# A change to a kernel

A Trainium2 kernel in raw Bass. Each change is traced through the code before it is run; then its result is given, and at the end why.

## The inputs

From the reference program:

~~~python
D_MODEL = 1024
BATCH = 1
SEQ = 128
DEPTH = 1
DEC_BATCH = 1
DEC_SEQ = 512
PAST_LEN = 128
GRID_W = 64
EPS = 1e-6
FOURIER_GROUPS = 8
FOURIER_GROUP_DIM = 128
FOURIER_DIM = FOURIER_GROUPS * FOURIER_GROUP_DIM
D_INNER = 2 * D_MODEL
HEAD_DIM = 64
N_HEADS = D_INNER // HEAD_DIM
N_GROUPS = 4
HEADS_PER_GROUP = N_HEADS // N_GROUPS
D_STATE = 128
GN = N_GROUPS * D_STATE
CONV_DIM = D_INNER + 2 * GN
CONV_W = 5
CHUNK = 128
COL_Z = FOURIER_DIM
COL_XBC = COL_Z + D_INNER
COL_DT = COL_XBC + CONV_DIM
COL_GATE = COL_DT + 2 * N_HEADS
D_IN_PROJ = COL_GATE + 2 * D_MODEL
PEER_HEADS = 8
N_KEYS = 128
N_EXPERTS = N_KEYS * N_KEYS
D_KEY = 256
HALF_KEY = D_KEY // 2
TOPK = 16
TOKEN_BLOCK = 128
kernel_name = 'hybrid_fnet_ssd_peer_diffusion_step'
_drawn_inputs = setup_inputs
def setup_inputs(seed: int = 0) -> dict:
    key = jax.random.key(seed)
    ks = jax.random.split(key, 32)
    f32 = jnp.float32
    nrm = lambda k, shape, s: jax.random.normal(k, shape, f32) * s
    dt0 = jnp.exp(jax.random.uniform(ks[14], (DEPTH, 2, N_HEADS), f32, np.log(1e-3), np.log(1e-1)))
    return {
        'x_prompt': nrm(ks[0], (BATCH, SEQ, D_MODEL), 1.0),
        'x_sample': nrm(ks[1], (DEC_BATCH, DEC_SEQ, D_MODEL), 1.0),
        'state_ssd': nrm(ks[2], (DEC_BATCH, DEPTH, 2, N_HEADS, HEAD_DIM, D_STATE), 0.1),
        'c': nrm(ks[3], (DEC_BATCH, D_MODEL), 1.0),
        'c_ctx': nrm(ks[4], (D_MODEL,), 1.0),
        'w_ada': nrm(ks[5], (DEPTH, D_MODEL, 6 * D_MODEL), 0.3 * D_MODEL ** -0.5),
        'b_ada': nrm(ks[6], (DEPTH, 6 * D_MODEL), 0.02),
        'norm_mix_pre': 1.0 + nrm(ks[7], (DEPTH, D_MODEL), 0.02),
        'norm_mix_post': 1.0 + nrm(ks[8], (DEPTH, D_MODEL), 0.02),
        'norm_ffn_pre': 1.0 + nrm(ks[9], (DEPTH, D_MODEL), 0.02),
        'norm_ffn_post': 1.0 + nrm(ks[10], (DEPTH, D_MODEL), 0.02),
        'w_in': nrm(ks[11], (DEPTH, D_MODEL, D_IN_PROJ), D_MODEL ** -0.5),
        'w_conv': nrm(ks[12], (DEPTH, CONV_W, CONV_DIM), CONV_W ** -0.5),
        'b_conv': nrm(ks[13], (DEPTH, CONV_DIM), 0.02),
        'a_log': jnp.log(jax.random.uniform(ks[15], (DEPTH, 2, N_HEADS), f32, 1.0, 16.0)),
        'dt_bias': dt0 + jnp.log(-jnp.expm1(-dt0)),
        'd_skip': 1.0 + nrm(ks[16], (DEPTH, 2, N_HEADS), 0.1),
        'ssd_norm': 1.0 + nrm(ks[17], (DEPTH, D_INNER), 0.02),
        'w_fourier': nrm(ks[18], (DEPTH, FOURIER_DIM, D_MODEL), FOURIER_DIM ** -0.5),
        'w_ssd_out': nrm(ks[19], (DEPTH, D_INNER, D_MODEL), D_INNER ** -0.5),
        'w_out': nrm(ks[20], (DEPTH, D_MODEL, D_MODEL), D_MODEL ** -0.5),
        'peer_query': nrm(ks[21], (DEPTH, D_MODEL, PEER_HEADS * D_KEY), D_MODEL ** -0.5),
        'peer_sub_keys': nrm(ks[22], (DEPTH, PEER_HEADS, 2, N_KEYS, HALF_KEY), HALF_KEY ** -0.5),
        'peer_u': nrm(ks[23], (DEPTH, N_EXPERTS, D_MODEL), D_MODEL ** -0.5),
        'peer_v': nrm(ks[24], (DEPTH, N_EXPERTS, D_MODEL), D_MODEL ** -0.5),
    }
def setup_inputs(seed=0):
    import zlib
    import numpy as np
    out = dict(_drawn_inputs(seed))
    spreads = {}
    factors = {'state_ssd': 3.555,
     'norm_mix_post': 4.766,
     'norm_ffn_post': 8.0,
     'd_skip': 2.868,
     'ssd_norm': 4.597}
    for name, (base, spread) in spreads.items():
        noise = np.random.default_rng([zlib.crc32(name.encode()), seed]).standard_normal(out[name].shape)
        drawn = base * np.exp(spread * noise) if base else spread * noise
        out[name] = __import__('jax').numpy.asarray(drawn.astype(out[name].dtype))
    for name, factor in factors.items():
        out[name] = (out[name] * factor).astype(out[name].dtype)
    return out
~~~

## The kernel

This version passes the check below. Parts that the changes do not touch are left out, as marked.

~~~python
from contextlib import ExitStack, contextmanager
import numpy as np
import concourse.bass as bass
from concourse import mybir
from concourse.bass import ds
F32 = mybir.dt.float32
BF16 = mybir.dt.bfloat16
U32 = mybir.dt.uint32
I32 = mybir.dt.int32
ACT = mybir.ActivationFunctionType
ALU = mybir.AluOpType
AX = mybir.AxisListType
P = 128
D = 1024
# ... lines 15 to 28 left out
PH, TOPK, NKEY = 8, 16, 128
# ... lines 30 to 33 left out
NS = NT * PH
# ... lines 35 to 77 left out
def query_unit(half, pair):
    return half + 2 * pair if half < 2 else 2 * half + pair
# ... lines 80 to 83 left out
CSTEPS = PH * TOPK + LEAD
# ... lines 85 to 88 left out
def gates_before():
    at, done, s = {}, 0, 0
    places = [(name, i) for name in WITH if name[:2] != "WO" for i in range(4)]
    for name, i in places + [(name, i) for i in range(4) for name in ("WO0", "WO1")]:
        at[name, i] = []
        while done >= TOPK * (s + 1):
# ... lines 95 to 99 left out
PICKS = PH * TOPK
APART, WHOLE = (1, 2), (3, 4)
GATHERED = 3 * PICKS
APART_LEAD = 40
V_ROWS, U_ROWS, LATE_ROWS = (0, 1, 2, 3), (4, 5, 6, 7), (6, 7, 8, 9)
def row_slot(kind, k):
    j = k - PICKS
    if kind == "u":
        if j < 0:
            return U_ROWS[k % 4]
# ... lines 110 to 115 stand in the diff
def turns(slots):
    seen, number, before = {}, [], []
    for k, slot in enumerate(slots):
        before.append(seen.get(slot, (0, None))[1])
        seen[slot] = (seen.get(slot, (0, None))[0] + 1, k)
        number.append(seen[slot][0])
    return number, before
ROW_TURN, ROW_BEFORE = turns([row_slot(kind, k) for kind, k in ROW_ORDER])
ROW_NUMBER = {row: n for n, row in enumerate(ROW_ORDER)}
ASTEPS = 2 * PICKS + APART_LEAD
# ... lines 126 to 128 left out
APART_TOP_AT = {16 * n - 9: n for n in range(3, 2 * PH)}
# ... lines 130 to 132 left out
UNIT = 4
# ... lines 134 to 137 left out
FIRST_ORDER = list(range(0, 32)) + list(range(56, 64)) + list(range(32, 56))
SECOND_ORDER = list(range(HALF))
# ... lines 140 to 150 left out
START_1 = sum(APART_BESIDE) + APART_EARLY
START_BETWEEN = START_1 + sum(APART_BUILD)
START_LAST = START_BETWEEN + APART_BETWEEN
def gates_of_apart():
    at = {}
    for n in range(2 * PH):
# ... lines 157 to 159 left out
        elif step < START_BETWEEN:
            where = ("build", (step - START_1) * UNITS // sum(APART_BUILD))
# ... lines 162 to 165 left out
        at.setdefault(where, []).append(PH + n)
    return at
APART_GATES = gates_of_apart()
GROUPS, IN_GROUP = 8, 2 * P // 8
# ... lines 170 to 172 left out
    at = {}
# ... lines 174 to 178 left out
NORM_STEP = max(PICKS + APART_LEAD, START_LAST)
NORM_TOPS = PH + min(n for j, n in APART_TOP_AT.items() if j > NORM_STEP)
# ... lines 181 to 183 left out
COPY_AT = {u + 1: i for u, i in BESIDE.items()}
# ... lines 185 to 189 left out
def loaded(n):
    slot, turn = n % 2, n // 2
    extra = 0
    if slot == 1 and n >= JOB_XBC:
# ... lines 194 to 207 left out
        start, before = self.n, self.marks
# ... lines 209 to 213 left out
def layer_kernel(nc, a, outs):
    y_out, st_out = outs
    with ExitStack() as ctx:
# ... lines 217 to 220 left out
        bank = [ctx.enter_context(nc.psum_tensor(f"bank{i}", [P, 512], F32)) for i in range(8)]
        shp = sb("shape_consts", [P, 7, P])
        sel = sb("sel_sb", [P, HEADS])
        ident, tri, ones = shp[:, 0, :], [shp[:, 1, :], shp[:, 2, :]], shp[:, 3, :]
# ... lines 225 to 240 left out
        iota16 = sb("iota16", [P, TOPK], BF16)
        KB = 256
        arena = sb("arena", [P, 200 * KB])
        def at(kb, n):
            o = int(kb * KB)
            assert o + n <= 200 * KB, (kb, n)
            return arena[:, o:o + n]
# ... lines 248 to 320 left out
        score_w = at(76, 2 * 16 * P).rearrange("p (t n) -> p t n", t=2)
        score_a = [at(kb, 2 * P) for kb in (*range(142, 150), *range(158, 162), 127.25, 128.25, 129.25, 130.25)]
        rowbuf = [at(kb, D) for kb in (166, 170, 174, 186, 92, 96, 190, 194, 110, 114)]
        pv_c, pv_a = at(135.25, D), [at(16, D), at(178, D)]
        tables_c = [at(125.75 + 0.5 * i, PICKS) for i in range(3)]
# ... lines 326 to 331 stand in the diff
        staged = [at(20 + 8 * i, HALF * IN_GROUP).rearrange("p (i t) -> p i t", i=HALF) for i in range(2)]
        gates_in = [at(131.25 + 4 * i, GROUPS * CHUNK * IN_GROUP).rearrange("p (g i t) -> p g i t", g=GROUPS, i=CHUNK)
                    for i in range(2)]
        blocks = [at(20 + 4 * i, D) for i in range(NSLOT)]
        Aw = at(44, HALF * 2 * P).rearrange("p (i t) -> p i t", i=HALF)
        def entries(which, n, count=1):
            first = PICKS
            got = tables_c[which][:, n:n + count] if n < first else tables_a[which][:, n - first:n - first + count]
            return got.bitcast(I32) if which == 0 else got
        IDX, DTAB, WTAB = range(3)
# ... lines 342 to 344 left out
        eq = at(122, 256).bitcast(BF16).rearrange("p (k n) -> p k n", n=TOPK)
        small = at(124, 12 * 32).rearrange("p (i n) -> p i n", i=12)
        v16, pick = small[:, 0], small[:, 1]
        i16, i16f = small[:, 2].bitcast(U32), small[:, 3, 0:TOPK].bitcast(BF16)
        tv, tp = small[:, 4, 0:TOPK], small[:, 4, TOPK:].bitcast(U32)
        tij, tijf = small[:, 5].bitcast(U32), small[:, 6, 0:TOPK].bitcast(BF16)
        dots = [small[:, 7, 0:TOPK], small[:, 11, 0:TOPK]]
        ge, ex = small[:, 7, TOPK:], small[:, 8, 0:TOPK]
        esum, erec = small[:, 9, 0:1], small[:, 9, 1:2]
        pstat = small[:, 10].rearrange("p (w i) -> p w i", w=8)
        esum_a, sums_w = small[:, 11, TOPK:], small[:, 8, TOPK:]
        iota = shp[:, 6, :]
        S = {}
        def s(name):
            if name not in S:
                S[name] = sem(name)
            return S[name]
        NAMES = ("consts_in x_in pos_in w_free tm_full tm_free tr_full tr_free cond_ready ada_rows ada_done coef_ready "
                 "identb_ready x_ready ssq1 var1 std1 xn_ready wdt_in dt_full nega v_ready softp dA_ready cs_full "
                 "tmc_ready exps_ready tabs_ready ch_full ch_free conv_done silu_done cb_full cb_done h0_in "
                 "xd_ready st_full st_free cst_out eb_ready dAg_ready e_full e_done m_done yo_full y_full csb_ready csT_full csT_ready "
# ... lines 366 to 372 stand in the diff
        w_in = [sem("w_slot0_in"), sem("w_slot1_in")]
        row_in = [sem(f"row_slot{i}_in") for i in range(10)]
        staged_out = [sem(f"staged_slot{i}_out") for i in range(2)]
        gates_sem = [sem(f"gates_slot{i}_in") for i in range(2)]
# ... lines 377 to 386 left out
        def _(sp):
            for nm in ("cst_out",):
                sp.nop().then_inc(s(nm), 16)
# ... lines 390 to 394 left out
            def load(n, src, cols, first=False, k=KT, off=0):
                if not first:
                    wait_alone(sp, s("w_free"), n - 1)
                dst = ring[n % 2 if isinstance(n, int) else load.slot]
                dst = dst.rearrange("p (k c) -> p k c", k=k)[:, :, off:off + cols]
                sp.dma_start(dst, src).then_inc(w_in[n % 2 if isinstance(n, int) else load.slot], 16)
# ... lines 401 to 405 left out
            with sp.Fori(1, NT) as i:
                for load.slot in range(2):
                    load(i * 2 + load.slot, wada[:, :, ds(i * 1024 + 512 * load.slot, 512)], 512)
# ... lines 409 to 413 left out
            def load_group(g):
                load.slot = 0
                load(g * 2 + JOB_XBC, win[:, :, ds(g * GC + COL_X, GC)], GC)
                load.slot = 1
# ... lines 418 to 534 left out
            sp.wait_ge(s("out_done"), 16 * NT)
            sp.wait_ge(s("cst_out"), NG * 32 + 16)
        @block.tensor
        def _(pe):
            for nm in ("y_full",):
                pe.nop().then_inc(s(nm), 1)
            mm = nc.tensor.matmul
# ... lines 542 to 545 left out
            def ada_rows(n, slot, first=False):
                pe.wait_ge(w_in[slot], (n - slot) * 8 + 16)
# ... lines 548 to 575 left out
            def xbc_tile(g, i, thirds=(0, 1, 2)):
# ... lines 577 to 585 left out
                for k in ks:
                    mm(bank[2][:, :], w[:, k, c0:c0 + P], hT[:, k, P:TOK], start=(k == 0), stop=(k == KT - 1),
                       skip_group_check=True)
# ... lines 589 to 594 left out
                if i == 3 or i == 5:
                    pe.wait_ge(s("ch_full"), g * 6 + i + 1)
                    pe.nop().then_inc(s("w_free"), 1)
# ... lines 598 to 610 left out
            mm(bank[0][:, 0:320], ones, dA.rearrange("p t h -> p (t h)"), start=True, stop=True).then_inc(s("cs_full"), 1)
            pe.wait_ge(s("identb_ready"), 1)
            def fourier_tile(q):
# ... lines 614 to 625 left out
                if t == NT - 1:
                    pe.wait_ge(s("tm_full"), q + 1)
                    pe.nop().then_inc(s("w_free"), 1)
            def scan_group(g, overlap):
# ... lines 630 to 646 left out
                for k, (d, c) in enumerate(STATES):
# ... lines 648 to 652 left out
                    mm(bank[k % 2][:, :], Btok[:, c, :], xd[:, k, :], start=True, stop=True).then_inc(s("st_full"), 1)
# ... lines 654 to 735 left out
            def over_positions(f):
# ... lines 737 to 740 left out
                half = Us[f // 4]
# ... lines 742 to 841 left out
            def out_of_tile(t):
                for j in range(2):
# ... lines 844 to 847 left out
                    for k in range(KT):
                        last = mm(bank[q % 5][:, :], rows_of(k), w[:, k, :], start=(k == 0), stop=(k == KT - 1))
# ... lines 850 to 861 left out
            def queries(half, pair):
                n = query_unit(half, pair)
                if half % 4 == 0 and pair == 0:
                    need(JOB["l", f"Q{half // 4}"])
                if n >= 4:
                    pe.wait_ge(s("fq_out"), n - 3)
                w = ring[JOB["l", f"Q{half // 4}"] % 2].rearrange("p (k c) -> p k c", k=KT)
                c0 = half % 4 * P
                for k in range(KT):
                    last = mm(bank[n % 4][:, 0:2 * P], w[:, k, c0:c0 + P], h2Tp[1 - pair][:, k, :],
                              start=(k == 0), stop=(k == KT - 1))
                last.then_inc(s("fq_full"), 1)
            def scores(h):
                for pair in range(2):
# ... lines 876 to 878 left out
                    for t in range(2):
                        for i in range(2):
                            last = mm(bank[4 + (2 * h + pair) % 4][:, (2 * t + i) * P:(2 * t + i + 1) * P],
# ... lines 882 to 893 left out
            for half in range(2, 2 * PH):
                queries(half, 0)
                queries(half, 1)
                if half % 2 == 0:
                    scores(half // 2 - 1)
            scores(PH - 1)
            def s_block(i):
# ... lines 901 to 905 left out
                for k in range(KT):
                    last = mm(bank[4 + n % 2][:, 0:2 * P], ut[:, k, :], h2Tp[1][:, k, :], start=(k == 0), stop=(k == KT - 1))
                last.then_inc(s("s_full"), 1)
            def turn_tables():
                pe.wait_ge(s("gw_done"), 1)
                for w, table in enumerate((ij_w[0], ij_w[1], d_w)):
                    for t in range(2):
                        last = nc.tensor.transpose(bank[6 + w // 2][:, (2 * w + t) % 4 * P:((2 * w + t) % 4 + 1) * P],
                                                   table[:, t, :], ident)
                last.then_inc(s("tw_full"), 1)
            def build_unit(u):
                pe.wait_ge(s("ihot_done"), u + 1)
                pe.wait_ge(s("jhot_done"), u + 1)
                if u >= 6:
                    pe.wait_ge(s("gs_staged"), u - 5)
                for t in range(UNIT):
                    last = mm(bank[GATE_BANKS[u % 6]][:, P * t:P * t + P], hot_j[u % HOTS][:, t, :],
                              hot_i[u % HOTS][:, t, :], start=True, stop=True)
                last.then_inc(s("g_full"), 1)
            def v_block(i):
# ... lines 926 to 930 left out
                for t in range(2):
                    for half in range(2):
                        last = mm(bank[2 * t + half][:, :], Aw[:, i % HALF, t * P:t * P + P], v[:, 512 * half:512 * half + 512],
                                  start=(i == 0), stop=(i == NKEY - 1), skip_group_check=True)
                last.then_inc(s("av_done"), 1)
            pe.wait_ge(s("fs_out"), 2 * PH)
# ... lines 937 to 940 left out
            pe.wait_ge(s("tw_out"), 1)
            for u in range(UNITS):
                build_unit(u)
            pe.wait_ge(s("g_done"), UNITS)
            pe.wait_ge(s("gs_staged"), UNITS)
            for i in SECOND_ORDER:
                v_block(i)
# ... lines 948 to 953 stand in the diff
            ch = Chain(act, s("act"))
            act.wait_ge(s("consts_in"), 16 * len(CONSTS))
            A(cond[:], cond[:], ACT.Silu).then_inc(s("cond_ready"), 1)
            A(hrow[:, 0, :], hrow[:, 0, :], ACT.Exp).then_inc(s("nega"), 1)
            def take_ada(n):
                act.wait_ge(s("w_free"), n + 1)
                A(adar[0:2, 512 * n:512 * n + 512], bank[n % 2][0:2, :], ACT.Copy).then_inc(s("ada_rows"), 1)
# ... lines 961 to 980 left out
            def into_cin(g, i):
# ... lines 982 to 984 left out
                A(cin[:, i % 2, 2:130], bank[3][:, 0:P], ACT.Copy)
                A(cin[:, i % 2, 134:646], bank[2][:, :], ACT.Copy).then_inc(s("ch_free"), 1)
# ... lines 987 to 999 left out
            def take_fourier(q):
# ... lines 1001 to 1004 left out
                A(Us[j][:, t, :], bank[2 + q % 2][:, :], ACT.Copy).then_inc(s("tm_free"), 1)
            def scan_exps(g, overlap):
# ... lines 1007 to 1015 left out
                A(cbT[:, 0:4, :], bank[4][:, :].rearrange("p (t c) -> p t c", t=4), ACT.Copy)
                A(cbT[:, 4, :], bank[7][:, 0:P], ACT.Copy).then_inc(s("cb_done"), 1)
# ... lines 1018 to 1083 left out
            def gates(item):
                act.wait_ge(s("u_used"), (item + 1) * TOPK)
# ... lines 1086 to 1090 left out
                if item:
                    act.wait_ge(s("w_done"), item)
                A(ex, entries(DTAB, item * TOPK, TOPK), ACT.Exp, accum_out=esum)
                A(ge, dots[item % 2], ACT.Gelu_apprx_tanh).then_inc(s("ge_done"), 1)
# ... lines 1095 to 1098 left out
            def turned(u, dst, j):
                act.wait_ge(s("tr_full"), u + 1)
                for i in range(4):
                    last = A(dst[:, i, :], bank[5 + u % 2][:, i * P:(i + 1) * P], ACT.Copy,
                             scale=ssdn[:, 4 * j + i:4 * j + i + 1])
# ... lines 1104 to 1109 left out
            def take_turned(u, dst):
                act.wait_ge(s("tr_full"), u + 1)
                A(dst, bank[5 + u % 2][:, :].rearrange("p (k t) -> p k t", k=4), ACT.Copy).then_inc(s("tr_free"), 1)
            def take_rows(u, kinds, who):
                for kind in kinds:
                    for h in range(2):
                        act.wait_ge(s("row_full"), u + 1)
                        A(rows[kind][who][:, 512 * h:512 * h + 512], bank[6 + h][:, :], ACT.Copy).then_inc(s("row_free"), 1)
# ... lines 1118 to 1120 left out
            def take_odd(f):
# ... lines 1122 to 1124 left out
                A(odds[f % 2], bank[f % 2][:, EVEN:LAT], ACT.Copy).then_inc(s("d2_act"), 1)
            for f in range(KT):
# ... lines 1127 to 1129 left out
                A(Pq[:, f % 2, 0:LAT], bank[5 + f % 2][:, :], ACT.Copy).then_inc(s("d1_act"), 1)
# ... lines 1131 to 1164 left out
            for j in range(4):
                act.wait_ge(s("ch_full"), 6 * NG + j + 1)
                A(qTc[:, 4 * j:4 * j + 4, :], bank[j % 2][:, :].rearrange("p (i t) -> p i t", i=4),
                  ACT.Copy).then_inc(s("ch_free"), 1)
            for u in range(4):
                act.wait_ge(s("sc_full"), u + 1)
                A(score_c[:, 512 * u:512 * u + 512], bank[(2, 3, 4, 7)[u]][:, :], ACT.Copy).then_inc(s("sc_free"), 1)
# ... lines 1172 to 1189 left out
            act.wait_ge(s("topk_done"), PH)
# ... lines 1191 to 1202 left out
            def take_h2(n):
                t = WO_ORDER[n]
                for h in range(2):
                    u = T_HL + 2 * n + h
                    act.wait_ge(s("tr_full"), u + 1)
                    A(h2Tp[t // 2 - (t % 2 == 0)][:, 4 * h:4 * h + 4, (t + 1) % 2 * P:((t + 1) % 2 + 1) * P],
                      bank[5 + u % 2][:, :].rearrange("p (k t) -> p k t", k=4), ACT.Copy).then_inc(s("tr_free"), 1)
# ... lines 1210 to 1223 left out
            def take_queries(half, pairs=(0, 1)):
                for pair in pairs:
                    n = query_unit(half, pair)
# ... lines 1227 to 1229 left out
                    A(qTl[n % 8], bank[n % 4][:, 0:2 * P], ACT.Copy).then_inc(s("fq_out"), 1)
            def take_scores(h):
                act.wait_ge(s("fs_full"), 2 * h + 1)
                A(score_w[:, :, 256 * h:256 * h + 256], bank[4 + (2 * h) % 4][:, :].rearrange("p (t n) -> p t n", t=2),
                  ACT.Copy).then_inc(s("fs_out"), 1)
                act.wait_ge(s("fs_full"), 2 * h + 2)
                for t in range(2):
                    last = A(score_a[PH * t + h], bank[4 + (2 * h + 1) % 4][:, 256 * t:256 * t + 256], ACT.Copy)
                last.then_inc(s("fs_out"), 1)
            def tile_norm(n, src, out):
                ch(A(out, src, ACT.Square, accum_out=pstat[:, n, 0:1]))
                A(pstat[:, n, 1:2], pstat[:, n, 0:1], ACT.Sqrt, bias=eps[:], scale=1.0 / D).then_inc(s("pv_done"), 1)
            yv = y_out.rearrange("(t p) c -> p t c", p=P)
            def store(t, turn):
                act.wait_ge(s("out_ready"), turn)
                nc.scalar.dma_start(yv[:, t, :], x1(t)).then_inc(s("out_done"), 16)
            late = list(range(GATES_DONE, PH))
# ... lines 1247 to 1251 left out
            for half in range(2, 2 * PH):
                take_queries(half)
                if half % 2 == 0:
                    take_scores(half // 2 - 1)
                if half == 8:
                    for item in late:
                        gates(item)
            take_scores(PH - 1)
            def take_s(n, i):
# ... lines 1261 to 1263 left out
                elif i == 32:
                    act.wait_ge(s("topw_done"), 2 * PH)
                elif i == 48:
                    act.wait_ge(s("u_used"), PICKS + 30)
                A(Aw[:, i % HALF, :], bank[4 + n % 2][:, 0:2 * P], ACT.Gelu_apprx_tanh).then_inc(s("s_out"), 1)
            for n, i in enumerate(FIRST_ORDER):
                take_s(n, i)
                if n == 20:
                    act.wait_ge(s("vc_used"), PICKS)
# ... lines 1273 to 1275 left out
                if n == 44:
                    act.wait_ge(s("topw_done"), 2 * PH)
                    A(d_w, d_w, ACT.Exp).then_inc(s("ew_done"), 1)
                for item in APART_GATES.get(("first", n), []):
                    gates(item)
                if n == 53:
                    act.wait_ge(s("tw_full"), 1)
                    A(turned_w[:, 0:2, :], bank[6][:, :].rearrange("p (w t) -> p w t", w=2), ACT.Copy)
                    A(turned_w[:, 2, :], bank[7][:, 0:2 * P], ACT.Copy).then_inc(s("tw_out"), 1)
            act.wait_ge(s("tw_out"), 1)
            def take_gates(u):
# ... lines 1287 to 1290 left out
                A(staged[u * UNIT // IN_GROUP % 2][:, :, first:first + UNIT],
                  bank[GATE_BANKS[u % 6]][:, :].rearrange("p (t i) -> p i t", t=UNIT)[:, HALF:, :],
                  ACT.Copy).then_inc(s("gs_staged"), 1)
            def weigh_i(u):
                act.wait_ge(s("ieq_done"), u + 1)
                for t in range(UNIT):
                    one = hot_i[u % HOTS][:, t, :]
                    last = A(one, one, ACT.Copy, scale=turned_w[:, 2, UNIT * u + t:UNIT * u + t + 1])
                last.then_inc(s("ihot_done"), 1)
            for u in range(HOTS):
                weigh_i(u)
            for u in range(UNITS):
                take_gates(u)
                if u + HOTS < UNITS:
                    weigh_i(u + HOTS)
                for item in APART_GATES.get(("build", u), []):
                    gates(item)
            for n, i in enumerate(SECOND_ORDER):
# ... lines 1309 to 1322 stand in the diff
                for half in range(2):
                    last = A(scratch[:, 512 * half:512 * half + 512], bank[2 * t + half][:, :], ACT.Square,
                             accum_out=pstat[:, 3 + t, 2 * half:2 * half + 1])
                last.then_inc(s("act"), 1)
                act.wait_ge(s("act"), ch.n + t + 1)
                A(pstat[:, 3 + t, 1:2], pstat[:, 3 + t, 0:1], ACT.Identity, bias=pstat[:, 3 + t, 2:3]).then_inc(s("pv_done"), 1)
            for t in range(2):
                act.wait_ge(s("pv_done"), 3 + t)
# ... lines 1331 to 1337 stand in the diff
        @block.gpsimd
        def _(pool):
            TT = nc.gpsimd.tensor_tensor
            with pool.Fori(0, NG) as g:
                x8 = [xtok[:, c, :].rearrange("p (r w) -> p r w", r=HG) for c in range(NT)]
# ... lines 1343 to 1362 left out
                    decay_dt(2 * c)
                    decay_dt(2 * c + 1)
                    x_skip(c)
            def row_free(kind, k):
# ... lines 1367 to 1373 stand in the diff
                nc.gpsimd.indirect_dma_start(
                    rowbuf[slot], None, a["peer_u"],
                    bass.IndirectOffsetOnAxis(ap=entries(IDX, k), axis=0)).then_inc(row_in[slot], 16)
            def v_row(k):
                row_free("v", k)
                slot = row_slot("v", k)
                nc.gpsimd.indirect_dma_start(
                    rowbuf[slot], None, a["peer_v"],
                    bass.IndirectOffsetOnAxis(ap=entries(IDX, k), axis=0)).then_inc(row_in[slot], 16)
            pool.wait_ge(s("sc_free"), 4)
            for j in range(CSTEPS):
                if j < PICKS:
                    if j % TOPK == 0:
                        pool.wait_ge(s("topk_done"), j // TOPK + 1)
# ... lines 1388 to 1392 left out
            asteps = iter(range(ASTEPS))
            def rows_of_apart(n):
                for _ in range(n):
# ... lines 1396 to 1398 left out
                    if j < 2 * PICKS:
                        if j % TOPK == 0:
                            pool.wait_ge(s("topk_done"), PH + j // TOPK + 1)
                        if j == 32:
                            pool.wait_ge(s("out_done"), 16)
                        u_row(PICKS + j)
                    if j >= APART_LEAD:
                        v_row(PICKS + j - APART_LEAD)
            rows_of_apart(START_1)
            def gate_block(n):
                pool.wait_ge(s("s_out"), HALF + n + 1)
                pool.wait_ge(gates_sem[n // CHUNK % 2], 16 * (n // CHUNK // 2 + 1))
                part = Aw[:, n, :].rearrange("p (g t) -> p g t", g=GROUPS)
                TT(part, part, gates_in[n // CHUNK % 2][:, :, n % CHUNK, :], ALU.mult).then_inc(s("gm_done"), 1)
# ... lines 1413 to 1418 left out
        def _(dve):
            for nm in ("y_free",):
                dve.nop().then_inc(s(nm), 1)
# ... lines 1422 to 1424 left out
            def rstd(cols, n, std_sem, var_sem, turn=1):
                TS(cols, cols, 1.0 / n, EPS, ALU.mult, ALU.add).then_inc(s(var_sem), 1)
                dve.wait_ge(s(std_sem), turn)
            dve.wait_ge(s("consts_in"), 16 * len(CONSTS))
            CP(identb[:], ident)
            CP(selb[:], sel[:])
            CP(iota16[:], shp[:, 6, 0:TOPK])
            V.memset(eps[:], EPS)
            CP(maskb[:], shp[:, 4:6, :]).then_inc(s("identb_ready"), 1)
            TT(dsum[:], hrow[:, 2, 0:HEADS], hrow[:, 2, HEADS:], ALU.add)
            dve.wait_ge(s("x_in"), 16 * NT)
            dve.wait_ge(s("pos_in"), 64)
            for t in range(1, NT):
                TT(x0[:, t, :], x0[:, t, :], pos0[:, t - 1, :], ALU.add).then_inc(s("x_ready"), 1)
# ... lines 1439 to 1445 left out
            ch(TT(mod[:], bank[7][:, 0:96].rearrange("p (m c) -> p m c", c=2),
                  adab[:].unsqueeze(2).broadcast_to([P, 48, 2]), ALU.add))
            for i, (m, n) in enumerate(((SC1, 0), (SC2, 2))):
                STT(scl[:, i], mod[:, m * 8:m * 8 + 8, :], 1.0, norms[:, n, :].unsqueeze(2).broadcast_to([P, KT, 2]),
                    ALU.add, ALU.mult)
# ... lines 1451 to 1455 left out
            for t in range(NT):
                who = 1 if t else 0
                for h in range(2):
                    u = T_NORM1 + 2 * t + h
                    dve.wait_ge(s("tr_full"), u + 1)
                    for i in range(4):
                        k = 4 * h + i
                        last = TS(hT[:, k, t * P:(t + 1) * P], bank[5 + u % 2][:, i * P:(i + 1) * P],
                                  scl[:, 0, k, who:who + 1], mod[:, SH1 * 8 + k, who:who + 1], ALU.mult, ALU.add)
# ... lines 1465 to 1480 left out
            TT(tmp, b0, ncs, ALU.add).then_inc(s("tmc_ready"), 1)
# ... lines 1482 to 1508 left out
            def scan_group(g, overlap):
# ... lines 1510 to 1524 left out
                for k, (d, c) in enumerate(STATES):
                    if c:
# ... lines 1527 to 1531 left out
                        TT(there, there, bank[k % 2][:, :], ALU.add).then_inc(s("st_free"), 1)
# ... lines 1533 to 1537 left out
                def chunk_out(c):
# ... lines 1539 to 1549 left out
                    TT(yc, yc, bank[5 + c % 2][:, :], ALU.add).then_inc(s("y_free"), 1)
# ... lines 1551 to 1590 left out
            def merge(who, name):
                j = int(name[-1])
                for i, t in enumerate(TILES[who]):
# ... lines 1594 to 1598 left out
                    TT(ao, ao, g_, ALU.add).then_inc(s("gt_used"), 1)
                    beside(who, name, i)
            def rstd(cols, n, turn):
                TS(cols, cols, 1.0 / n, EPS, ALU.mult, ALU.add).then_inc(s("var"), 1)
                dve.wait_ge(s("std"), turn)
                ch(V.reciprocal(cols, cols))
            def rstd_y(first, end, turn):
                dve.wait_ge(s("sq_done"), max(SQ_Y[t, 3] for t in range(first, end)))
                cols = stat[:, 30 + first:30 + end]
                ch(V.tensor_reduce(cols, stat[:, 10 + 4 * first:10 + 4 * end].rearrange("p (t j) -> p t j", j=4), AX.X, ALU.add))
                TS(cols, cols, 1.0 / DI, EPS, ALU.mult, ALU.add).then_inc(s("var"), 1)
                dve.wait_ge(s("std"), turn)
                V.reciprocal(cols, cols).then_inc(s("rstdy"), 1)
            def add_mix(t):
# ... lines 1613 to 1615 left out
                ch(TT(cols, stat[:, 36 + 2 * t:37 + 2 * t], stat[:, 37 + 2 * t:38 + 2 * t], ALU.add))
                rstd(cols, D, ROOT_M[t])
                ch(STT(mix(t), mix(t), cols, row(0, t), ALU.mult, ALU.mult))
                TT(x1(t), x1(t), mix(t), ALU.add).then_inc(s("x1_done"), 1)
            def make_h2(t, tmp_, dst):
# ... lines 1621 to 1623 left out
                TT(dst, tmp_, row(2, t), ALU.add).then_inc(s("h2_ready"), 1)
# ... lines 1625 to 1630 left out
            def top(item):
                t, h = divmod(item, PH)
# ... lines 1633 to 1636 left out
                src = (score_c[:, h * 256:h * 256 + 256] if t == 0 else score_a[item - PH] if t in APART
                       else score_w[:, t - 3, h * 256:h * 256 + 256])
                src = src.rearrange("p (h n) -> p h n", h=2)
                for half in range(2):
                    best16(v16[:, 16 * half:16 * half + 16], i16[:, 16 * half:16 * half + 16],
                           src[:, half, :], sw2[:, half, :])
                CP(i16f, i16)
                ch(TT(cand.rearrange("p (a b) -> p a b", a=TOPK),
                      v16[:, 0:16].unsqueeze(2).broadcast_to([P, 16, 16]),
                      v16[:, 16:32].unsqueeze(1).broadcast_to([P, 16, 16]), ALU.add))
                best16(tv, tp, cand, cand2)
                over = entries(DTAB, item * TOPK, TOPK) if t not in WHOLE else d_w[:, t - 3, TOPK * h:TOPK * h + TOPK]
# ... lines 1649 to 1657 left out
                ch(V.tensor_reduce(pick, eq, AX.X, ALU.add))
                if t in WHOLE:
                    for half in range(2):
                        last = CP(ij_w[half][:, t - 3, TOPK * h:TOPK * h + TOPK], pick[:, 16 * half:16 * half + 16])
                    last.then_inc(s("topw_done"), 1)
                else:
                    STT(entries(IDX, item * TOPK, TOPK), pick[:, 0:16], float(NKEY), pick[:, 16:32],
                        ALU.mult, ALU.add).then_inc(s("topk_done"), 1)
            def u_dot(k):
                item, m = divmod(k, TOPK)
                slot = row_slot("u", k)
                to = dots[item % 2][:, m:m + 1] if item < PH else entries(WTAB, k)
                dve.wait_ge(row_in[slot], 16 * ROW_TURN[ROW_NUMBER["u", k]])
                V.tensor_tensor_reduce(out=rowbuf[slot], in0=rowbuf[slot], in1=h2c if item < PH else h2a[:, item // PH - 1, :],
                                       scale=1.0, scalar=0.0, op0=ALU.mult, op1=ALU.add, accum_out=to).then_inc(s("u_used"), 1)
            def weights(item):
                dve.wait_ge(s("ge_done"), item + 1)
                if item < PH:
                    ch(V.reciprocal(erec, esum))
                    STT(entries(WTAB, item * TOPK, TOPK), ge, erec, ex, ALU.mult, ALU.mult).then_inc(s("w_done"), 1)
                else:
# ... lines 1679 to 1684 stand in the diff
                dve.wait_ge(row_in[slot], 16 * ROW_TURN[ROW_NUMBER["v", k]])
# ... lines 1686 to 1692 stand in the diff
                    u_dot(j)
                if LEAD - 1 <= j < CSTEPS - 1 and j % TOPK == LEAD - 1 - TOPK:
                    weights(j // TOPK - 1)
                    dve.wait_ge(s("w_done"), j // TOPK)
                if j >= LEAD:
                    v_add(j - LEAD)
                if j in TOPS_AT:
                    top(TOPS_AT[j])
            steps = iter(range(CSTEPS))
# ... lines 1702 to 1712 left out
            def put_fourier(f):
# ... lines 1714 to 1717 left out
                TT(ft[:, EVEN:LAT][:, ::-1], even, odd, ALU.add)
# ... lines 1719 to 1757 left out
            for t in LAT4:
                last = TT(x1(t), x1(t), pos1[:, t - 1, :], ALU.add)
# ... lines 1760 to 1766 left out
            asteps = iter(range(ASTEPS))
            def apart_steps(n):
                for _ in range(n):
                    j = next(asteps, None)
                    if j is None:
                        return
                    if j < 2 * PICKS:
                        u_dot(PICKS + j)
# ... lines 1775 to 1781 stand in the diff
                        top(PH + APART_TOP_AT[j])
                    if j == ASTEPS - 8:
                        results_whole()
                    if j == RESULT_1_AT:
                        result(1, pv_a[0], row(3, 1), 2, 1)
            def result(t, pv, gain, done, n):
                dve.wait_ge(s("pv_done"), done)
                ch(V.reciprocal(pstat[:, n, 2:3], pstat[:, n, 1:2]))
                ch(STT(pv, pv, pstat[:, n, 2:3], gain, ALU.mult, ALU.mult))
                TT(x1(t), pv, x1(t), ALU.add).then_inc(s("out_ready"), 1)
            def results_whole():
                for t in WHOLE:
                    dve.wait_ge(s("pv_done"), 2 + t)
                    ch(V.reciprocal(pstat[:, t, 2:3], pstat[:, t, 3:4]))
                    for half in range(2):
                        part = slice(512 * half, 512 * half + 512)
                        ch(STT(pv_a[0][:, part], bank[2 * (t - 3) + half][:, :], pstat[:, t, 2:3], row(3, 1)[:, part],
                               ALU.mult, ALU.mult))
                    TT(x1(t), pv_a[0], x1(t), ALU.add).then_inc(s("out_ready"), 1)
            def weigh_whole():
                dve.wait_ge(s("ew_done"), 1)
                by_head = d_w.rearrange("p t (h k) -> p (t h) k", h=PH)
                ch(V.tensor_reduce(sums_w, by_head, AX.X, ALU.add))
                ch(V.reciprocal(sums_w, sums_w))
                TT(by_head, by_head, sums_w.unsqueeze(2).broadcast_to([P, 2 * PH, TOPK]), ALU.mult).then_inc(s("gw_done"), 1)
            def equal(u):
                if u >= HOTS:
                    dve.wait_ge(s("g_full"), u - HOTS + 1)
                for w, hot, done in ((0, hot_i, "ieq_done"), (1, hot_j, "jhot_done")):
# ... lines 1811 to 1815 left out
            def gate_unit(u):
# ... lines 1817 to 1819 left out
                part = Aw[:, :, UNIT * u:UNIT * u + UNIT]
                TT(part, part, bank[GATE_BANKS[u % 6]][:, :].rearrange("p (t i) -> p i t", t=UNIT)[:, 0:HALF, :],
# ... lines 1822 to 1831 left out
            for h in range(PH):
                top(3 * PH + h)
                top(4 * PH + h)
                context_steps(CTX_BESIDE[h])
                if h in APART_TOP_BESIDE:
                    top(PH + APART_TOP_BESIDE[h])
                if h == 6:
                    result(0, pv_c, row(3, 0), 1, 0)
                apart_steps(APART_BESIDE[h])
            apart_steps(SOFTMAX_AT)
            weigh_whole()
            apart_steps(APART_EARLY - SOFTMAX_AT)
# ... lines 1844 to 1849 stand in the diff
    i = np.arange(P)
    shp = np.zeros((P, 7, P), f)
    shp[:, 0] = np.eye(P)
    shp[:, 1] = i[:, None] <= i[None, :]
    shp[:, 2] = i[:, None] >= i[None, :]
# ... lines 1855 to 1870 left out
def layout(i):
    cols = lambda v, n: np.ascontiguousarray(np.asarray(v).reshape(n, P).T)
    i = {k: np.asarray(v) for k, v in i.items()}
# ... lines 1874 to 1891 left out
    return {k: np.ascontiguousarray(v) for k, v in out.items()}
def kernel(**inputs):
# ... lines 1894 to 1897 left out
    args = {k: nc.dram_tensor(f"in_{k}", v.shape, mybir.dt.from_np(v.dtype), kind="ExternalInput").ap()
            for k, v in arrays.items()}
# ... lines 1900 to 1902 left out
    r = run_bass_kernel_spmd(nc, [{f"in_{k}": v for k, v in arrays.items()}], core_ids=[0]).results[0]
# ... lines 1904 to 1906 left out
~~~

## The check

Each version is built for the chip and then run in the instruction-level simulator with its race detector on. The run must end, and the outputs must be finite and agree with the reference within bounds. A version can fail by a data race, a semaphore race, a deadlock, NaN or inf, wrong values, a read of memory that it has not written, or a refusal by the build. The simulator fills memory that was never written with NaN and refuses most reads of bytes that still belong to an earlier tile. The race detector takes semaphore waits and drains, with what follows from them, as order. Queue order serves between TensorE's matmuls and transposes, except in the row-tile case below; on another engine it does not order a compute instruction's write after an earlier compute instruction's read, whatever the distance. It also counts as data races, when nothing orders them, two engines on one PSUM bank and 32-partition quadrant, reads included; two matmuls from different row tiles of one tiling mode into one bank and quadrant; and two Pool instructions in which different Q7 cores both read or both write the same 16 partitions, the cores being counted from each operand's start partition. A wait on an engine's compute instruction covers its earlier compute instructions. Most reads of SBUF or PSUM bytes last written under another tensor's name are refused, padding included.

## Change 1, to the kernel above

~~~diff
--- before.py
+++ after.py
@@ -110,6 +110,13 @@
         return (U_ROWS + V_ROWS)[j % 8] if j < 32 else LATE_ROWS[j % 4]
     late = k - (GATHERED - APART_LEAD)
     return V_ROWS[k % 4] if late < 0 else (V_ROWS + LATE_ROWS)[late % 8]
+BY_PE = frozenset(list(range(GATHERED - APART_LEAD - 30, GATHERED - APART_LEAD)) + list(range(GATHERED - APART_LEAD, GATHERED, 2)))
+PE_PICKS = sorted(BY_PE)
+V_COUNT = {}
+for k_ in range(GATHERED):
+    V_COUNT[k_] = sum(p < k_ for p in PE_PICKS) if k_ in BY_PE else k_ - sum(p < k_ for p in PE_PICKS)
+DVE_PICKS = GATHERED - len(PE_PICKS)
+DIAGS = 4
 ROW_ORDER = ([row for j in range(PICKS + LEAD) for row in [("u", j)] * (j < PICKS) + [("v", j - LEAD)] * (j >= LEAD)]
              + [row for j in range(2 * PICKS + APART_LEAD)
                 for row in [("u", PICKS + j)] * (j < 2 * PICKS) + [("v", PICKS + j - APART_LEAD)] * (j >= APART_LEAD)])
@@ -326,6 +333,7 @@
         tables_a = [at(kb, 2 * PICKS) for kb in (198, 199, 108)]
         ij_w = [at(kb, 2 * PICKS).rearrange("p (t n) -> p t n", t=2) for kb in (109, 139.25)]
         d_w = at(140.25, 2 * PICKS).rearrange("p (t n) -> p t n", t=2)
+        diags = [at(139.25 + 0.5 * i, P) for i in range(DIAGS)]
         turned_w = at(131.25, 3 * 2 * P).rearrange("p (w t) -> p w t", w=3)
         hot_i = [at(kb, UNIT * P).rearrange("p (t i) -> p t i", t=UNIT) for kb in (134.25, 136.25, 118, 120)]
         hot_j = [at(36 + 2 * i, UNIT * P).rearrange("p (t j) -> p t j", t=UNIT) for i in range(HOTS)]
@@ -366,7 +374,7 @@
                  "y_free xD_ready d1_full d1_act d1_dve d2_act d2_full d2_free chm_in posm_in gt_used "
                  "sq_done var std rstdy row_full row_free x1c_in x1_in pos1_in x1_done h2_ready "
                  "keys_in keys_l_in fq_full fq_out fs_full fs_out sc_full sc_free topk_done topw_done ge_done w_done u_used "
-                 "vc_used pv_done out_ready out_done ew_done gw_done tw_full tw_out ieq_done ihot_done jhot_done "
+                 "vc_used vp_used wa_done diag_done pv_summed pv_done out_ready out_done ew_done gw_done tw_full tw_out ieq_done ihot_done jhot_done "
                  "g_full g_done gs_staged gm_done s_full s_out av_done dve act waited")
         for nm in NAMES.split():
             s(nm)
@@ -948,6 +956,17 @@
                 s_block(HALF + i)
             for i in SECOND_ORDER:
                 v_block(HALF + i)
+            def row_by_weight(n):
+                k = PE_PICKS[n]
+                slot = row_slot("v", k)
+                pe.wait_ge(s("diag_done"), n + 1)
+                pe.wait_ge(row_in[slot], 16 * ROW_TURN[ROW_NUMBER["v", k]])
+                for half in range(2):
+                    last = mm(bank[6 + half][:, :], diags[n % DIAGS], rowbuf[slot][:, 512 * half:512 * half + 512],
+                              start=(n == 0), stop=(n == len(PE_PICKS) - 1), skip_group_check=True)
+                last.then_inc(s("vp_used"), 1)
+            for n in range(len(PE_PICKS)):
+                row_by_weight(n)
         @block.scalar
         def _(act):
             A = nc.scalar.activation
@@ -1309,14 +1328,29 @@
                 take_s(HALF + n, HALF + i)
                 for item in APART_GATES.get(("between", n), []):
                     gates(item)
+            first_item = PE_PICKS[0] // TOPK
+            def diag(n):
+                act.wait_ge(s("wa_done"), PE_PICKS[n] // TOPK - first_item + 1)
+                if n >= DIAGS:
+                    act.wait_ge(s("vp_used"), n - DIAGS + 1)
+                A(diags[n % DIAGS], ident, ACT.Copy, scale=entries(WTAB, PE_PICKS[n])).then_inc(s("diag_done"), 1)
+            diag_numbers = iter(range(len(PE_PICKS)))
+            def diags_of(items):
+                for n in diag_numbers:
+                    diag(n)
+                    if n + 1 == len(PE_PICKS) or PE_PICKS[n + 1] // TOPK >= items:
+                        return
             for n, item in enumerate(APART_GATES.get(("last",), [])):
                 gates(item)
+                if item > first_item + 1:
+                    diags_of(item - 1)
                 if n == 0:
                     act.wait_ge(s("vc_used"), 2 * PICKS)
                     act.wait_ge(s("topk_done"), NORM_TOPS)
                     tile_norm(1, pv_a[0], scratch[:, 0:D])
                 if n == 2:
                     store(1, 2)
+            diags_of(3 * PH - 1)
             act.wait_ge(s("av_done"), NKEY)
             act.wait_ge(s("topk_done"), 3 * PH)
             for t in range(2):
@@ -1331,7 +1365,8 @@
                 A(pstat[:, 3 + t, 3:4], pstat[:, 3 + t, 1:2], ACT.Sqrt, bias=eps[:], scale=1.0 / D).then_inc(s("pv_done"), 1)
             store(3, 3)
             store(4, 4)
-            act.wait_ge(s("vc_used"), 3 * PICKS)
+            diags_of(3 * PH)
+            act.wait_ge(s("pv_summed"), 2)
             ch.n += 2
             tile_norm(2, pv_a[1], scratch[:, 0:D])
             store(2, 5)
@@ -1367,7 +1402,10 @@
                 before = ROW_BEFORE[ROW_NUMBER[kind, k]]
                 if before is not None:
                     kind_before, k_before = ROW_ORDER[before]
-                    pool.wait_ge(s("u_used" if kind_before == "u" else "vc_used"), k_before + 1)
+                    if kind_before == "u":
+                        pool.wait_ge(s("u_used"), k_before + 1)
+                    else:
+                        pool.wait_ge(s("vp_used" if k_before in BY_PE else "vc_used"), V_COUNT[k_before] + 1)
             def u_row(k):
                 row_free("u", k)
                 slot = row_slot("u", k)
@@ -1679,6 +1717,8 @@
                     w = entries(WTAB, item * TOPK, TOPK)
                     ch(V.reciprocal(erec, esum_a[:, item - PH:item - PH + 1]))
                     ch(STT(w, w, erec, entries(DTAB, item * TOPK, TOPK), ALU.mult, ALU.mult))
+                    if (item + 1) * TOPK > PE_PICKS[0]:
+                        dve.nop().then_inc(s("wa_done"), 1)
             def v_add(k):
                 slot, w = row_slot("v", k), entries(WTAB, k)
                 pv = pv_c if k < PICKS else pv_a[k // PICKS - 1]
@@ -1686,7 +1726,7 @@
                 if k % PICKS == 0:
                     TS(pv, rowbuf[slot], w, None, ALU.mult).then_inc(s("vc_used"), 1)
                 else:
-                    dve.wait_ge(s("vc_used"), k)
+                    dve.wait_ge(s("vc_used"), V_COUNT[k])
                     STT(pv, rowbuf[slot], w, pv, ALU.mult, ALU.add).then_inc(s("vc_used"), 1)
             def context_step(j):
                 if j < PH * TOPK:
@@ -1775,7 +1815,8 @@
                     if j >= APART_LEAD:
                         if j % TOPK == APART_LEAD % TOPK:
                             weights(PH + (j - APART_LEAD) // TOPK)
-                        v_add(PICKS + j - APART_LEAD)
+                        if PICKS + j - APART_LEAD not in BY_PE:
+                            v_add(PICKS + j - APART_LEAD)
                     if j in APART_TOP_AT:
                         if APART_TOP_AT[j] == NORM_TOPS - PH:
                             dve.wait_ge(s("pv_done"), 2)
@@ -1844,6 +1885,11 @@
             dve.wait_ge(s("tw_out"), 1)
             build()
             apart_steps(ASTEPS)
+            dve.wait_ge(s("vc_used"), DVE_PICKS)
+            dve.wait_ge(s("vp_used"), len(PE_PICKS))
+            for half in range(2):
+                part = pv_a[1][:, 512 * half:512 * half + 512]
+                TT(part, part, bank[6 + half][:, :], ALU.add).then_inc(s("pv_summed"), 1)
             result(2, pv_a[1], row(3, 1), 7, 2)
 def shape_constants():
     f = np.float32
~~~

### Trace

1. Hunks in order.
   - `BY_PE`, `PE_PICKS`, `V_COUNT`, `DVE_PICKS`, `DIAGS = 4`: some v picks move from DVE to PE.
   - `diags`: four 128-float buffers in the arena from 139.25.
   - New semaphores `vp_used`, `wa_done`, `diag_done`, `pv_summed`.
   - PE: `row_by_weight` accumulates into banks 6 and 7 after the last `v_block`.
   - ACT: `diag`/`diags_of` between and after the last gates. The wait before `tile_norm(2, ...)` becomes `pv_summed` 2.
   - Pool: `row_free` waits on `vp_used` or `vc_used` through `V_COUNT`.
   - DVE: `wa_done` nop in `weights`, `V_COUNT` in `v_add`, PE picks skipped, and a final add of banks 6 and 7 into `pv_a[1]`.

2. Numbers. PICKS = 8*16 = 128, GATHERED = 384, APART_LEAD = 40. The first range is 314..343 (30 picks), the second is 344, 346, ..., 382 (20 picks). So there are 50 PE picks and DVE_PICKS = 334. V_COUNT[314] = 0, V_COUNT[320] = 6, V_COUNT[345] = 314 (345 less the 31 PE picks below it). `vc_used` totals 128 + 206 = 334, which the final wait names. For k below 314 the counts are unchanged, so `act.wait_ge(s("vc_used"), 2 * PICKS)` keeps its meaning.

3. Do the diags overwrite live bytes? KB is 256 floats, so they cover 139.25..141.25, exactly `ij_w[1]` (139.25..140.25) and `d_w` (140.25..141.25). The last readers of those are the transposes in `turn_tables`. ACT has passed `act.wait_ge(s("tw_full"), 1)` earlier, and PE got there through `gw_done`, which follows the DVE accesses. `pv_c` and the second `gates_in` start at 135.25, and their 4 KB stride ends at 139.25. `score_a` begins at 142. No overlap shows in the printed layout.

4. Are banks 6 and 7 free? `v_block` uses banks 0 to 3 and `s_block` 4 and 5. PE waited on `tw_out`, then on `g_done` and `gs_staged` at UNITS, before the v blocks, so earlier readers of 6 and 7 are done. `start=(n == 0)` clears each bank once, as the Trainium skill asks of the first matmul of a group. DVE reads them only after `vp_used` 50. That closes the bank question.

5. Operands. `A(diags[...], ident, ACT.Copy, scale=entries(WTAB, k))` has a [P, 1] scale, as `weigh_i` has. The matmul is diag [128,128] by row [128,512] in fp32, one bank per half, and gives w[m]*row[m,:]. Legal and numerically right. The weight is ordered by `wa_done`, whose nop follows the `ch(STT(...))` that writes it; `Chain` itself is left out.

6. `wa_done` counts. `(item + 1) * 16 > 314` first holds at item 19, and `first_item` = 314//16 = 19. Items 19 to 23 give five increments, matching `PE_PICKS[n] // TOPK - 19 + 1`.

7. Now the new loop: Pool waits for PE, PE for ACT's diag, ACT for `u_used`, DVE for Pool's rows. On Pool, step j issues `u_row(128 + j)` and then `v_row(88 + j)`. v rows with k < 344 use `V_ROWS[k % 4]`, so from k = 132 on such a `v_row(k)` waits for pick k-4. The first such PE wait is `v_row(318)` at j = 230, which needs pick 314 consumed.

8. Which gates come in ACT's last loop? `if n == 2: store(1, 2)` must run for tile 1 to be stored, so that list has at least three items. If the gates go in increasing order these include 21, 22 and 23; the assigning lines are partly left out. `NORM_TOPS` takes a minimum over j > NORM_STEP with j at most 231, so START_LAST is at most 230. Pool therefore need not reach j = 230 before its last stretch.

9. First trip, item 21. `gates(21)` waits `u_used` 352, whose last row is u 351 at j = 223, before any PE wait. It passes. Then `diags_of(20)` emits n = 0..5, picks 314..319. At n = 5, PE_PICKS[6] = 320 and 320//16 = 20 >= 20, so it returns. `wa_done` 1 comes from `weights(19)` at DVE step j = 40 + 16*11 = 216, already passed. diag 4 and diag 5 need `vp_used` 1 and 2, which rows 314 and 315 (j = 226, 227) provide. PE thus reaches `vp_used` 6 once rows 318 and 319 land.

10. Middle trip, item 22. `gates(22)` opens with `act.wait_ge(s("u_used"), (item + 1) * TOPK)` = 368, so `u_dot(367)` must finish. Its row is issued by Pool at j = 239. Can Pool get there?
    - j = 230..235: `v_row(318..323)` wait for picks 314..319, `vp_used` 1..6. These pass.
    - j = 236: `u_row(364)` is issued. Then `v_row(324)`, slot 0, follows pick 320 in slot 0. It waits `vp_used` >= V_COUNT[320] + 1 = 7.

11. Who raises `vp_used` to 7? `row_by_weight(6)`, which waits `diag_done` 7, which is `diag(6)` on ACT for pick 320. That is emitted only by `diags_of(21)`, called after `gates(22)` returns. ACT is held inside `gates(22)`.

12. Could `u_used` reach 368 without Pool? With u rows issued up to 364, DVE completes `u_dot(364)`, so `u_used` stops at 365, and DVE then waits on `row_in` for row 365. Could another slot let Pool past? `late = 324 - 344` is negative, so only slots 0..3 serve v rows here, and Pool's queue is in order. Three u rows (365, 366, 367) lie behind the blocked instruction. Placing item 22 earlier on ACT would not help, since no diag exists before the last loop.

13. Remaining places. In the old code DVE consumed pick 320 by itself at j = 232, so this cycle did not exist. The late slots for k >= 344 and the `pv_summed` sum show no fault, but the run does not get that far.

14. Weighing. The cycle ACT `gates(22)` -> DVE `u_dot(367)` -> Pool behind `v_row(324)` -> PE pick 320 -> ACT `diag(6)` rests on printed counts and in-order queues, and holds on every schedule. No race or bad read was found ahead of it. The forecast is a deadlock.

Verdict before the run: it deadlocks (chance of passing: 4 in 100).

### Result

The version deadlocked.

~~~text
DeadlockException: Deadlock detected!
simulate(): machine quiescent with 21 timeline(s) still parked — deadlock:
  core 0 I-12517: parked on SemWait { wait: SyncWait { sync_type: semaphore, id: 185, ant_name: Some("vp_used"), wait_mode: sem_ge_imm, wait_value: Some(7), wait_reg: None }, receive_overhead_ns: 8 }
  core 0 I-18300: parked on SemWait { wait: SyncWait { sync_type: semaphore, id: 218, ant_name: Some("row_slot7_in"), wait_mode: sem_ge_imm, wait_value: Some(1408), wait_reg: None }, receive_overhead_ns: 7 }
  core 0 I-6421: parked on SemWait { wait: SyncWait { sync_type: semaphore, id: 187, ant_name: Some("diag_done"), wait_mode: sem_ge_imm, wait_value: Some(7), wait_reg: None }, receive_overhead_ns: 12 }
[cut]
~~~

## Trying a fix

Steps 10 to 12: the `vp_used` 7 and `diag_done` 7 parks match Pool at `v_row(324)` and PE at pick 320; `row_slot7_in` 1408, turn 88, is `u_dot(365)`. ACT's line is cut. Each item's diags must precede the next `gates`, after `tile_norm`, before `store(1, 2)`.

~~~diff
--- before.py
+++ after.py
@@ -1343,13 +1343,12 @@
             for n, item in enumerate(APART_GATES.get(("last",), [])):
                 gates(item)
-                if item > first_item + 1:
-                    diags_of(item - 1)
                 if n == 0:
                     act.wait_ge(s("vc_used"), 2 * PICKS)
                     act.wait_ge(s("topk_done"), NORM_TOPS)
                     tile_norm(1, pv_a[0], scratch[:, 0:D])
+                if item > first_item + 1:
+                    diags_of(item)
                 if n == 2:
                     store(1, 2)
-            diags_of(3 * PH - 1)
             act.wait_ge(s("av_done"), NKEY)
             act.wait_ge(s("topk_done"), 3 * PH)
~~~

After `gates(21)` come diags through pick 335, needing `weights(20)` at j = 232 and row 331 at j = 243. After `gates(22)` come those through 350, needing j = 248 and 255. Neither needs a later gate. Item 22's diags carry DVE to `results_whole` at j = 288, so the old tail call goes. The left-out `RESULT_1_AT` and gate list are likely compatible. Races past j = 236, never yet run, are the remaining risk. Chance of passing: 82 in 100.

The patched version passed the check.

The run confirms that the cycle is gone and that the later diags, sum and stores finish; the patched version was not run on a chip. The patch cures the fault and keeps all 50 PE picks. "must precede" is too strong: `gates(22)` needs picks 320 to 322. The place before `store(1, 2)` rests on a guess at left-out lines. The place after `tile_norm` matters if item 21 is the first gate of the list: its diags now need `weights(20)` at j = 232, while DVE waits for `pv_done` 2, which `tile_norm(1, ...)` raises, at j = 231 at the latest, so putting them ahead of it would deadlock.

## Why change 1 failed

The rule comes from the code's waits and in-order issue: an engine may not wait for work queued behind a wait that only its own later instruction releases. Before the change DVE consumed these picks itself, so releasing the slots of picks 320 to 322 needed no ACT instruction behind `gates(22)`; their weights needed only the gates of item 20. The Trainium skill's hang page lists an unsatisfiable set of semaphore waits as a cause, so a chip would hang too (not run).

The trace in hindsight. The forecast was right; steps 10 to 12 decided it and hold.

Step 3's "`score_a` begins at 142" is not exact: four of its entries lie from 127.25 to 131.25, which do not meet the diag buffers either. Recounted: 50 PE picks, 334 DVE picks, `wa_done` 1 at j = 216.

Step 3 rests partly on a left-out line: the end of the second `gates_in` at 139.25 needs the kernel's own `CHUNK`, which is not printed. Step 8 assumed that the gates come in increasing order, with the assigning lines partly left out.

The pass of the patched version supports the diag buffers, banks 6 and 7 and the final sum, which the patch does not touch.

To carry over. When part of a row-consuming stream moves to another engine behind an operand that a third engine makes, find the last row that each of the third engine's earlier waits needs, and check that every slot reuse queued ahead of that row can be released without an operand the third engine makes later.
